# A change to a kernel

A Trainium2 kernel in raw Bass. Each change is traced through the code before it is run; then its result is given, and at the end why.

## The inputs

From the reference program:

~~~python
D_MODEL = 2048
BATCH = 1
SEQ = 512
DEPTH = 1
DEC_BATCH = 8
DEC_SEQ = 8
PAST_LEN = 4096
PAGE_SIZE = 128
D_MIX = D_MODEL
D_CONV = D_MIX // 2
CONV_W = 3
ML_HEADS = 4
ML_DV = (D_MIX // 2) // ML_HEADS
ML_DK = ML_DV // 2
ML_CHUNK = 64
D_FF = ((8 * D_MODEL + 3 * 256 - 1) // (3 * 256)) * 256
EPS = 1e-6
_SPLITS = (D_CONV, D_CONV, D_CONV,
           ML_HEADS * ML_DK, ML_HEADS * ML_DK, ML_HEADS * ML_DV, ML_HEADS * ML_DV,
           ML_HEADS, ML_HEADS)
N_IN = sum(_SPLITS)
_SPLIT_IDX = [sum(_SPLITS[: i + 1]) for i in range(len(_SPLITS) - 1)]
kernel_name = "hybrid_shortconv_mlstm_step"
_drawn_inputs = setup_inputs
def setup_inputs(seed: int = 0) -> dict:
    key = jax.random.key(seed)
    ks = jax.random.split(key, 24)
    nrm = jax.random.normal
    f32 = jnp.float32
    return {
        "x_prompt": nrm(ks[0], (BATCH, SEQ, D_MODEL), f32),
        "x_sample": nrm(ks[1], (DEC_BATCH, DEC_SEQ, D_MODEL), f32),
        "state_conv": nrm(ks[2], (DEPTH, DEC_BATCH, CONV_W - 1, D_CONV), f32),
        "state_mlstm_C": 0.3 * nrm(ks[3], (DEPTH, DEC_BATCH, ML_HEADS, ML_DK, ML_DV), f32),
        "state_mlstm_n": 0.5 * nrm(ks[4], (DEPTH, DEC_BATCH, ML_HEADS, ML_DK), f32),
        "state_mlstm_m": 0.5 * nrm(ks[5], (DEPTH, DEC_BATCH, ML_HEADS), f32),
        "norm1_g": 1.0 + 0.02 * nrm(ks[6], (DEPTH, D_MODEL), f32),
        "w_in": nrm(ks[7], (DEPTH, D_MODEL, N_IN), f32) * D_MODEL ** -0.5,
        "b_igate": -2.0 + 0.1 * nrm(ks[8], (DEPTH, ML_HEADS), f32),
        "b_fgate": jnp.linspace(3.0, 6.0, ML_HEADS, dtype=f32)[None] + 0.1 * nrm(ks[9], (DEPTH, ML_HEADS), f32),
        "conv_w": nrm(ks[10], (DEPTH, CONV_W, D_CONV), f32) * CONV_W ** -0.5,
        "conv_out_g": 1.0 + 0.02 * nrm(ks[11], (DEPTH, D_CONV), f32),
        "mlstm_out_g": 1.0 + 0.02 * nrm(ks[12], (DEPTH, ML_HEADS * ML_DV), f32),
        "w_out": nrm(ks[13], (DEPTH, D_MIX, D_MODEL), f32) * D_MIX ** -0.5,
        "norm2_g": 1.0 + 0.02 * nrm(ks[14], (DEPTH, D_MODEL), f32),
        "w_ffn_gate": nrm(ks[15], (DEPTH, D_MODEL, D_FF), f32) * D_MODEL ** -0.5,
        "w_ffn_up": nrm(ks[16], (DEPTH, D_MODEL, D_FF), f32) * D_MODEL ** -0.5,
        "w_ffn_down": nrm(ks[17], (DEPTH, D_FF, D_MODEL), f32) * D_FF ** -0.5,
        "final_norm_g": 1.0 + 0.02 * nrm(ks[18], (D_MODEL,), f32),
    }
def setup_inputs(seed=0):
    import zlib
    import numpy as np
    out = dict(_drawn_inputs(seed))
    spreads = {}
    factors = {'conv_out_g': 4.746, 'mlstm_out_g': 8.0, 'norm2_g': 4.59, 'final_norm_g': 2.839}
    for name, (base, spread) in spreads.items():
        noise = np.random.default_rng([zlib.crc32(name.encode()), seed]).standard_normal(out[name].shape)
        drawn = base * np.exp(spread * noise) if base else spread * noise
        out[name] = __import__('jax').numpy.asarray(drawn.astype(out[name].dtype))
    for name, factor in factors.items():
        out[name] = (out[name] * factor).astype(out[name].dtype)
    return out
~~~

## The kernel

This version passes the check below. Parts that the changes do not touch are left out, as marked.

~~~python
from contextlib import ExitStack
import concourse.bass as bass
from concourse import mybir
P = 128
ALU = mybir.AluOpType
ACT = mybir.ActivationFunctionType
F32 = mybir.dt.float32
F32R = mybir.dt.float32r
EPS = 1e-6
XTW = 96
BLK_A, BLK_B = 4, 6
ds = bass.ds
class Chain:
    def __init__(self, eng, sem):
        self.eng, self.sem, self.n, self.terms = eng, sem, 0, []
    def value(self):
        v = self.n
        for reg, per in self.terms:
            v = reg * per + v
        return v
    def link(self, ins):
        ins.then_inc(self.sem, 1)
        self.n += 1
        self.eng.wait_ge(self.sem, self.value())
    def enter(self, reg, per):
        self.terms.append((reg, per))
        return self.n
    def leave(self, start, times, what):
        _, per = self.terms.pop()
        assert self.n - start == per, f"{what}: {self.n - start} links in a round"
        self.n = start + per * times
def hybrid_trunk_step(nc, x_prompt, x_sample, state_conv, state_C, state_n, state_m, norm1_g, w_in,
# ... lines 33 to 35 left out
    TP, D = x_prompt.shape[1], x_prompt.shape[2]
    NB, TS = x_sample.shape[0], x_sample.shape[1]
    T = TP + NB * TS
    HT = T // 2
    KT = D // P
    H, DK, DV = state_C.shape[2:]
    CW, DC = conv_w.shape[1:]
    NG = DC // P
    GH = NG // H
    FF = w_gate.shape[2]
    FT = FF // P
    NCH = 4
    FC = FT // NCH
    CH = P
    NC = TP // CH
    SW = T - TP
    XT = T // XTW
    assert T % (2 * XTW) == 0 and DK == P and DV == 2 * P and FC * NCH == FT and GH == 2
    assert DC == KT * P // 2 and H * DV == DC and SW == 64 and NC * CH == TP and CW == 3
    COL_B, COL_C, COL_X = 0, DC, 2 * DC
    COL_Q = 3 * DC
    COL_K = COL_Q + H * DK
    COL_V = COL_K + H * DK
    COL_O = COL_V + H * DV
    COL_G = COL_O + H * DV
# ... lines 61 to 63 left out
    TILES_H = 6 + 3 * GH
    I_OUT = 1 + H * TILES_H
    I_FFN = I_OUT + KT
    PER_CH = 2 * FC + KT
    HALVES = tuple((n, a) for a in range(2) for n in (KT - 2, KT - 1))
    N_RES = KT - 2 + len(HALVES)
    XH = XT // 2
    K_FULL = (4, 4, 4, 4)
    K_DOWN = (3, 3, 3, 2)
    assert sum(K_FULL) == KT and sum(K_DOWN) == FC
    MIX_K = tuple(range(NG, KT)) + tuple(range(NG))
    X_PIECES = ((0, 2), (2, 2), (4, 4), (8, 4), (12, 4))
    SMALLS = 10
    SQ_ACT = 4
    X_LAST = {k0 + n - 1: b for b, (k0, n) in enumerate(X_PIECES)}
    assert sum(n for _, n in X_PIECES) == KT
    QS = float(DK) ** -0.5
    with ExitStack() as ctx:
        sem = lambda name: ctx.enter_context(nc.semaphore(name))
        used = [0]
        base = nc.sbuf_base + 31 & ~31
        def at(name, shape, dt, off):
            return nc.alloc_sbuf_tensor_at(name, shape, dt, offset=base + off)
        def nbytes(shape):
            n = 4
            for s in shape[1:]:
                n *= s
            return n + 31 & ~31
        def keep(name, shape, dt=F32):
            t = at(name, shape, dt, used[0])
            used[0] += nbytes(shape)
            return t
        TOK = [P, 2, HT]
# ... lines 97 to 114 left out
        XB = KT * T * 4
        def region(start):
            pos = [R0 + start]
            def take(name, shape, dt=F32):
                t = at(name, shape, dt, pos[0])
                pos[0] += nbytes(shape)
                assert base + pos[0] <= nc.sbuf_usable_end, (name, base + pos[0])
                return t
            take.pos = pos
            return take
# ... lines 125 to 200 left out
        ps = ctx.enter_context(nc.psum_tensor("ps", [P, 8, 512], F32))
# ... lines 202 to 249 left out
        def _(sp):
            def load(i, w_k, col, k_halves, first=False):
                for half, (k0, n) in enumerate(k_halves):
                    if not first:
                        sp.wait_ge(lo_done, 4 * (i - 2) + 2 * half + 2)
                        sp.sem_inc(halves_free, 1)
                    sp.dma_start(wraw[:, half, 0:n, :], w_k[:, ds(k0, n), ds(col, P)]).then_inc(raw_in[half], 16)
# ... lines 257 to 267 left out
            def head(h, first=False):
                i = h * TILES_H + 1
                cols = [h * DK + COL_Q, h * DK + COL_K, h * DV + COL_V, h * DV + (COL_V + P),
                        h * DV + COL_O, h * DV + (COL_O + P)]
                for g in range(GH):
                    cols += [h * (GH * P) + (c + g * P) for c in (COL_C, COL_X, COL_B)]
                for j, col in enumerate(cols):
                    load(i + j, w_in_k, col, full, first=first and j == 0)
                    if first and j == 0:
                        small_inputs()
            def small_inputs():
                def small(dst, src):
                    sp.dma_start(dst, src).then_inc(small_in, 16)
# ... lines 281 to 296 left out
            def chunk(c, downs):
                with sp.Fori(0, FC) as f:
                    i = c * PER_CH + f * 2 + I_FFN
                    load(i, w_gate_k, c * (FC * P) + f * P, full)
                    load(i + 1, w_up_k, c * (FC * P) + f * P, full)
                with sp.Fori(0, downs) as n:
                    i = c * PER_CH + n + (I_FFN + 2 * FC)
                    load(i, w_down_k, n * P, ((c * FC, 6), (c * FC + 6, 5)))
# ... lines 305 to 313 left out
            for t in range(XT):
                half, place = divmod(t, XH)
                if place == 1:
                    sp.wait_ge(ya_ready, half + 1)
# ... lines 318 to 326 left out
        def _(pe):
            def gemm(i, hi, lo, ks, sizes, parts, ready=None, between={}, halves=(0, 1)):
                pe.wait_ge(tile_read, i)
                where = [(out, j == 0, j == count - 1) for count, out in parts for j in range(count)]
# ... lines 331 to 352 left out
            def gates(k):
                pe.wait_ge(x_lo, k + 1)
                for moving in (xhi, xlo):
                    for a in range(2):
                        mm = pe.matmul(pair(0)[:, a, :], gw[:, k, :], moving[:, 2 * k + a, :],
                                       start=k == 0 and moving is xhi, stop=k == KT - 1 and moving is xlo)
                if k % 4 == 3:
                    mm.then_inc(w_used, 1)
# ... lines 361 to 390 left out
            def spread_rstd():
                pe.wait_ge(diag_ok, 1)
                for t in range(XT):
                    mm = one(ps[:, BLK_B + t // 3, (t % 3) * XTW:(t % 3 + 1) * XTW], ones[0:XTW, :], diag[:, t, :])
                mm.then_inc(rb_mm, 1)
            def gates_by_head():
                pe.wait_ge(lf_c_ok, 1)
                pe.wait_ge(rstd_ok, 1)
                for src, c0, bank in ((gate, 0, BLK_A), (col["lf"], 0, BLK_B)):
                    for t in range(XT):
                        mm = pe.transpose(ps[0:H, bank + t // 3, (t % 3) * XTW:(t % 3 + 1) * XTW],
                                          src[:, t, c0:c0 + H], ident[0:XTW, 0:XTW])
                mm.then_inc(gates_t, 1)
            def columns_l():
                pe.wait_ge(l_ok, 1)
                for c in range(NC + 1):
                    n = CH if c < NC else SW
                    mm = pe.transpose(ps[0:n, BLK_A, c * H:(c + 1) * H], row["l"][:, c * CH:c * CH + n],
                                      ident[0:H, 0:H])
                mm.then_inc(l_t, 1)
            heads = range(KT)
            def head_tile(h, j, between={}):
                i = h * TILES_H + 1 + j
                gemm(i, xhi, xlo, heads, K_FULL, [(KT, pair(1 + j))], between=between)
# ... lines 415 to 421 left out
                def tile(j, between={}):
                    head_tile(h, j, between)
# ... lines 424 to 443 left out
                def v_by_token(bank, src, done):
                    for c in range(NC + 1):
                        n = CH if c < NC else SW
                        b, col = (bank, c * P) if c < NC else (bank + 1, 0)
                        mm = pe.transpose(ps[0:n, b, col:col + P], src[:, c * CH:c * CH + n], ident[:])
                    mm.then_inc(done, 1)
# ... lines 450 to 491 left out
                    mm = one(ps[:, BLK_A + a, 0:HT], ones[:], kf[:, a, :])
                mm.then_inc(hs_mm, 1)
                tile(9)
                tile(10)
                tile(11)
                if not last:
                    head_tile(h + 1, 0)
                    head_tile(h + 1, 1)
            def tails_by_row():
                pe.wait_ge(tails_ok, 1)
                pe.transpose(ps[0:(NB + 1) * H, BLK_A + 1, 384:384 + P], n_out[:], ident[:])
                for g in range(NG):
                    b, c = BLK_B + g // 4, (g % 4) * P
                    mm = pe.transpose(ps[0:2 + 2 * NB, b, c:c + P], tails[:, g, :], ident[:])
                mm.then_inc(tail_mm, 1)
            with pe.Fori(0, H - 1) as h:
                round_of_head(h, False)
            round_of_head(H - 1, True)
            def conv_squares():
                pe.wait_ge(ssc_ok, 2 * H)
                pe.wait_ge(rows_out, 1)
                for a in range(2):
                    mm = one(ps[:, BLK_A + a, 0:HT], ones[:], ssq_c[:, a, :])
                mm.then_inc(ssc_mm, 1)
            def mix_ready(n):
                pe.wait_ge(mix_lo, n + 1)
                if n == NG:
                    pe.wait_ge(rows_out, 1)
            def out_tile(i, slot, between={}, ready=None):
                gemm(i, mixhi, mixlo, MIX_K, K_FULL, [(KT - NG, pair(slot)), (NG, conv_pair(slot))],
                     ready=ready, between=between)
            out_tile(I_OUT, I_OUT, {1: tails_by_row, NG + 1: conv_squares}, mix_ready)
            out_tile(I_OUT + 1, I_OUT + 1, {NG: lambda: pe.wait_ge(rc_in, 1)})
            with pe.Fori(1, KT // 2) as n2:
                for p in range(2):
                    out_tile(n2 * 2 + (I_OUT + p), I_OUT + p)
            def up_tile(i, p, between={}, ready=None):
                gemm(i, xhi, xlo, heads, K_FULL, [(KT, pair(I_FFN + p))], ready=ready, between=between)
            def up(i):
                for p in range(2):
                    up_tile(i + p, p)
            def down(i, c, slot, halves=(0, 1), between={}):
                def ready(n):
                    if n in (0, FC - 1):
                        pe.wait_ge(h_lo, c * FC + (FC - 1 if n == 0 else FC))
                gemm(i, hhi, hlo, range(FC), K_DOWN, [(FC, pair(slot))], ready=ready,
                     halves=halves, between=between)
            def norm_squares():
                pe.wait_ge(ss2_ok, KT)
                for a in range(2):
                    mm = one(ps[:, BLK_A + a, 0:HT], ones[:], ssq2[:, a, :])
                mm.then_inc(ss2_mm, 1)
            up_tile(I_FFN, 0, {8: norm_squares}, lambda n: pe.wait_ge(x1_lo, n + 1))
            up_tile(I_FFN + 1, 1)
            with pe.Fori(0, NCH - 1) as c:
                i0 = c * PER_CH + I_FFN
                with pe.Fori(1, FC) as f:
                    up(i0 + f * 2)
                with pe.Fori(0, KT // 2) as n2:
                    for p in range(2):
                        down(i0 + n2 * 2 + (2 * FC + p), c, I_FFN + p)
                up(i0 + PER_CH)
            i0 = I_FFN + (NCH - 1) * PER_CH
            with pe.Fori(1, FC) as f:
                up(i0 + f * 2)
            def turn(n, p, halves=(0, 1)):
                pe.wait_ge(zg_n, n + 1)
                if isinstance(n, int) and n < 2:
                    pass
                else:
                    pe.wait_ge(out_read, n - 1)
                for t in [a * XH + b for a in halves for b in range(XH)]:
                    src = zgn[:, p, t // 3, (t % 3) * XTW:(t % 3 + 1) * XTW]
                    mm = pe.transpose(ps[0:XTW, 4 + 2 * p + t // 3, (t % 3) * P:(t % 3 + 1) * P], src, ident[:])
                mm.then_inc(out_t, 1)
            i1 = i0 + 2 * FC
            down(i1, NCH - 1, I_FFN)
            down(i1 + 1, NCH - 1, I_FFN + 1)
            turn(0, 0)
            down(i1 + 2, NCH - 1, I_FFN)
            turn(1, 1)
            down(i1 + 3, NCH - 1, I_FFN + 1)
            with pe.Fori(2, KT // 2 - 1) as n2:
                turn(n2 * 2 - 2, 0)
                down(n2 * 2 + i1, NCH - 1, I_FFN)
                turn(n2 * 2 - 1, 1)
                down(n2 * 2 + (i1 + 1), NCH - 1, I_FFN + 1)
            def result_squares(a):
                pe.wait_ge(ssf_ok, KT + 2 * a)
                for t in range(a * XH, (a + 1) * XH):
                    mm = one(ps[0:XTW, 2 - 2 * a, t:t + 1], ssq_f[:, a, (t - a * XH) * XTW:(t - a * XH + 1) * XTW],
                             ones[:, 0:1])
                mm.then_inc(rf_mm, 1)
            def turn_half(j):
                turn(KT - 2 + j, j % 2, (HALVES[j][1],))
            def down_half(j, between={}):
                down(i1 + KT - 2 + j, NCH - 1, I_FFN + j, (HALVES[j][1],), between)
            def first_half_done():
                turn_half(1)
                result_squares(0)
            turn(KT - 4, 0)
            down_half(0)
            turn(KT - 3, 1)
            down_half(1)
            turn_half(0)
            down_half(2, {6: first_half_done})
            down_half(3, {6: lambda: turn_half(2)})
            turn_half(3)
            result_squares(1)
        @block.scalar
        def _(act):
            def hi(i, q, sizes=K_FULL, gain=None):
                s0, n = sum(sizes[2 * (q // 2):q]), sizes[q]
                if gain is None:
                    act.wait_ge(raw_in[q // 2], i * 16)
                else:
                    act.wait_ge(gained, gain)
                act.wait_ge(w_used, 4 * (i - 1) + q + 1)
                act.activation(whi[:, q, 0:n, :], wraw[:, q // 2, s0:s0 + n, :], ACT.Copy).then_inc(hi_done, 1)
            act.dma_start(g1_rows[:], norm1_g.rearrange("l (k p) -> (l k) p", p=P)).then_inc(g1_in, 16)
            act.dma_start(gw_raw[:], w_in_k[:, :, COL_G:COL_G + 2 * H]).then_inc(gw_in, 16)
            act.wait_ge(ident_ok, 2)
            act.activation(rstd_col[:, 0:1], ident[:, 0:1], ACT.Copy)
            act.wait_ge(gw_g, 1)
            act.activation(gw[:, :, 0:2 * H], gw_raw[:], ACT.Copy).then_inc(gw_hi, 1)
            def square(b, t):
                k0, n = X_PIECES[b]
                x = xtok[:, t, k0 * P:(k0 + n) * P]
                act.activation(x, x, ACT.Square, accum_out=ss_part[:, t, b:b + 1]).then_inc(ss_ok, 1)
            squares = []
            for k in range(KT):
                p0 = 2 * (k % 3 + 1)
                act.wait_ge(xt_done, k + 1)
                act.activation(xhi[:, 2 * k:2 * k + 2, :], ps[:, p0:p0 + 2, 0:HT], ACT.Copy).then_inc(x_hi, 1)
                if k in X_LAST:
                    squares += [(X_LAST[k], t) for t in range(SQ_ACT)]
                if squares:
                    square(*squares.pop(0))
                if k in (KT - 4, KT - 2):
                    q = (k - (KT - 4)) // 2
                    hi(1, q, gain=q + 1)
            for b, t in squares:
                square(b, t)
            hi(1, 2, gain=3)
            hi(1, 3, gain=4)
            act.wait_ge(rb_rec, 1)
            act.activation(rstd_col[0:XTW, :], ss_col[0:XTW, :], ACT.Sqrt).then_inc(rstd_c_ok, 1)
            hi(2, 0, gain=5)
            act.wait_ge(ax_ok, 1)
            act.activation(col["e"][:], col["ax"][:], ACT.Exp, scale=-1.0).then_inc(e_ok, 1)
            act.wait_ge(u_ok, 1)
            act.activation(col["ln"][:], col["u"][:], ACT.Ln).then_inc(ln_ok, 1)
            hi(2, 1, gain=6)
            act.wait_ge(m_ok, 1)
            act.activation(rows[64:64 + H, :], row["m"][:], ACT.Exp, scale=-1.0).then_inc(rows_ok, 1)
            hi(2, 2, gain=7)
            hi(2, 3, gain=8)
            act.wait_ge(pre_ok, 1)
            act.activation(rows[32:32 + H, :], row["pre"][:], ACT.Exp).then_inc(rows_ok, 1)
            act.wait_ge(rows_ok, 2)
            hi(3, 0, gain=9)
            act.activation(rows_hi[:], rows[:], ACT.Copy).then_inc(rows_hi_ok, 1)
            hi(3, 1, gain=10)
            hi(3, 2, gain=11)
            act.dma_start(p_m.rearrange("l b h -> h (l b)"), m_out[:, 0:1]).then_inc(small_out, 16)
            act.dma_start(s_m.rearrange("l b h -> (l h) b"), m_out[:, 1:1 + NB], allow_slow_non_contiguous=True).then_inc(small_out, 16)
            def load_state(h):
                act.dma_start(cs[:], state_C[0, :, ds(h, 1)].rearrange("b h k v -> k (b h) v")).then_inc(cs_in, 16)
            load_state(0)
            hi(3, 3, gain=12)
            def mix_high(n):
                k = MIX_K[n]
                act.activation(mixhi[:, 2 * k:2 * k + 2, :], mixf[:, 2 * k:2 * k + 2, :],
                               ACT.Copy).then_inc(mix_hi, 1)
            def round_of_head(h, last):
                i = h * TILES_H + 1
                hv = h + 1
                def quarter(j, q):
                    n = i + (j + 1)
                    if last and j == TILES_H - 1:
                        out_hi(0, q)
                    else:
                        hi(n, q, gain=4 * (n - 1) + q + 1)
                act.wait_ge(bc_mm, hv)
                for c in range(NC):
                    act.activation(wgt[:, c, :], side(BLK_A)[:, c * CH:(c + 1) * CH], ACT.Exp,
                                   bias=colh[:, c:c + 1])
                act.activation(wgt[0:SW, NC, 0:SW], ps[0:SW, BLK_A + 3, 0:SW], ACT.Exp,
                               bias=colh[0:SW, NC:NC + 1]).then_inc(w_exp, 1)
                for j in (2, 3, 4):
                    for q in range(4):
                        quarter(j, q)
                for o in range(2):
                    quarter(5 + o, 0)
                    quarter(5 + o, 1)
                    act.wait_ge(tile_read, i + (4 + o + 2))
                    act.activation(so[:, o], so[:, o], ACT.Sigmoid).then_inc(so_ok, 1)
                    quarter(5 + o, 2)
                    quarter(5 + o, 3)
                act.wait_ge(state_ok, hv)
                act.dma_start(p_C[0, 0, ds(h, 1)].rearrange("h k v -> (h k) v"),
                              cst[:, NC - 1, 0:DV]).then_inc(c_out, 16)
                quarter(7, 0)
                quarter(7, 1)
                quarter(7, 2)
                quarter(7, 3)
                quarter(8, 0)
                act.wait_ge(h_ok, hv)
                act.activation(kf[:], h0[:], ACT.Square)
                act.activation(qf[:], h1[:], ACT.Square).then_inc(hsq_ok, 1)
                quarter(8, 1)
                quarter(8, 2)
# ... lines 704 to 738 left out
                act.activation(sqy[:], mixf[:, ds(h * 4 + 2, 2), :], ACT.Square).then_inc(ysq_ok, 1)
                if last:
                    mix_high(15)
                else:
                    act.wait_ge(c_out, h * 32 + 32)
                    load_state(h + 1)
                    for j in (12, 13):
                        for q in range(4):
                            quarter(j, q)
            def out_hi(n, q):
                if q < 2:
                    hi(n + I_OUT, q)
                else:
                    hi(n + I_OUT, q, gain=n * 2 + (4 * (I_OUT - 1) + q - 1))
            with act.Fori(0, H - 1) as h:
                round_of_head(h, False)
            round_of_head(H - 1, True)
            act.wait_ge(rows_out, 1)
            act.dma_start(s_n.rearrange("l b h d -> (l b h) d"), n_rows[0:NB * H, :]).then_inc(small_out, 16)
            act.dma_start(p_n.rearrange("l b h d -> (l b h) d"), n_rows[NB * H:(NB + 1) * H, :]).then_inc(small_out, 16)
            act.dma_start(p_conv.rearrange("l b r d -> (l b r) d"), conv_rows[0:2, :]).then_inc(small_out, 16)
            act.dma_start(s_conv.rearrange("l b r d -> (l b r) d"), conv_rows[2:, :]).then_inc(small_out, 16)
            def out_tile(n, nxt):
                for q in range(4):
                    nxt(q)
                act.wait_ge(x1_ok, n + 1)
                act.activation(xhi[:, ds(n * 2, 2), :], x1[:], ACT.Copy).then_inc(x1_hi, 1)
                act.activation(sq2[:], x1[:], ACT.Square).then_inc(x1_sq, 1)
            GB = 4 * (I_OUT - 1) + 2 * KT
            def ffn_gain(c, f, p, q):
                return GB + c * (8 * FC) + f * 8 + (4 * p + q + 1)
            for q in range(4):
                out_hi(1, q)
            act.wait_ge(rc_in, 1)
            act.activation(rh[:], rh[:], ACT.Sqrt).then_inc(rc_ok, 1)
            out_tile(0, lambda q: None)
            with act.Fori(1, KT - 1) as n:
                out_tile(n, lambda q: out_hi(n + 1, q))
            out_tile(KT - 1, lambda q: hi(I_FFN, q, gain=GB + q + 1))
            for q in range(2):
                hi(I_FFN + 1, q, gain=ffn_gain(0, 0, 1, q))
            act.wait_ge(r2_in, 1)
            act.activation(rstd[:], rstd[:], ACT.Sqrt).then_inc(r2_ok, 1)
            hi(I_FFN + 1, 2, gain=ffn_gain(0, 0, 1, 2))
            hi(I_FFN + 1, 3, gain=ffn_gain(0, 0, 1, 3))
            def up(c, f, i, nxt, begun=False):
                if not begun:
                    for q in range(4):
                        hi(i + 1, q, gain=ffn_gain(c, f, 1, q))
                act.wait_ge(tile_read, i + 2)
                act.activation(sact[:], gact[:], ACT.Sigmoid).then_inc(s_ok, 1)
                for q in range(4):
                    nxt(q)
                act.wait_ge(tile_read, i + 3)
                act.activation(hhi[:, ds(f * 2, 2), :], hf[:], ACT.Copy).then_inc(h_hi, 1)
            def up_phase(c, i0, begun=False):
                up(c, 0, i0, lambda q: hi(i0 + 2, q, gain=ffn_gain(c, 1, 0, q)), begun)
                with act.Fori(1, FC - 1) as f:
                    up(c, f, i0 + f * 2, lambda q: hi(i0 + f * 2 + 2, q, gain=ffn_gain(c, f + 1, 0, q)))
                i = i0 + 2 * (FC - 1)
                up(c, FC - 1, i, lambda q: hi(i + 2, q, K_DOWN))
            def chunk(c, first):
                i0 = c * PER_CH + I_FFN
                up_phase(c, i0, first)
                with act.Fori(0, KT - 1) as n:
                    for q in range(4):
                        hi(i0 + n + (2 * FC + 1), q, K_DOWN)
                for q in range(4):
                    hi(i0 + PER_CH, q, gain=ffn_gain(c + 1, 0, 0, q))
            chunk(0, True)
            with act.Fori(1, NCH - 1) as c:
                chunk(c, False)
            c, i0 = NCH - 1, I_FFN + (NCH - 1) * PER_CH
            up_phase(c, i0)
            def last_down(n, p, nxt, halves=slice(0, 2)):
                nxt()
                act.wait_ge(tile_read, n + (i1 + 2))
                act.activation(sqf[:, halves], zf[:, p, halves], ACT.Square).then_inc(z_sq, 1)
            def put(n, p, tile=None, halves=(0, 1)):
                act.wait_ge(out_t, n + 1)
                col = ds((n if tile is None else tile) * P, P)
                for b in halves:
                    ins = act.activation(otok[:, 3 * b:3 * b + 3, col],
                                         ps[0:XTW, 4 + 2 * p + b, 0:3 * P].rearrange("p (c f) -> p c f", f=P),
                                         ACT.Copy)
                ins.then_inc(out_read, 1)
            i1 = i0 + 2 * FC
            def all_hi(i):
                for q in range(4):
                    hi(i, q, K_DOWN)
            last_down(0, 0, lambda: all_hi(i1 + 1))
            last_down(1, 1, lambda: all_hi(i1 + 2))
            put(0, 0)
            last_down(2, 0, lambda: all_hi(i1 + 3))
            with act.Fori(1, KT // 2 - 2) as m:
                last_down(m * 2 + 1, 1, lambda: all_hi(m * 2 + (i1 + 2)))
                put(m * 2 - 1, 1)
                last_down(m * 2 + 2, 0, lambda: all_hi(m * 2 + (i1 + 3)))
                put(m * 2, 0)
            last_down(KT - 3, 1, lambda: all_hi(i1 + KT - 2))
            put(KT - 5, 1)
            def half_step(j, nxt):
                last_down(KT - 2 + j, j % 2, nxt, slice(HALVES[j][1], HALVES[j][1] + 1))
            def put_half(j):
                put(KT - 2 + j, j % 2, HALVES[j][0], (HALVES[j][1],))
            def scale_half(a):
                act.wait_ge(rf_in, a + 1)
                c = ss_col[0:XTW, a * XH:(a + 1) * XH]
                act.activation(c, c, ACT.Sqrt).then_inc(rf_ok, 1)
                act.wait_ge(rf_ok, a + 1)
                t = a * XH + 1
                act.mul(otok[:, t, :], otok[:, t, :], ss_col[0:XTW, t:t + 1]).then_inc(ya_ready, 1)
            half_step(0, lambda: all_hi(i1 + KT - 1))
            put(KT - 4, 0)
            half_step(1, lambda: all_hi(i1 + KT))
            put(KT - 3, 1)
            i = i1 + KT + 1
            hi(i, 0, K_DOWN)
            put_half(0)
            hi(i, 1, K_DOWN)
            hi(i, 2, K_DOWN)
            put_half(1)
            scale_half(0)
            half_step(2, lambda: hi(i, 3, K_DOWN))
            half_step(3, lambda: None)
            put_half(2)
            put_half(3)
            scale_half(1)
            act.wait_ge(small_out, 16 * 6)
        @block.gpsimd
        def _(pool):
            pool.memset(ident[:], 0.0).then_inc(ident_ok, 1)
            pool.wait_ge(ident_ok, 1)
            pool.affine_select(out=ident[:], in_=ident[:], compare_op=ALU.not_equal, fill=1.0, base=0,
                               pattern=[[-1, P]], channel_multiplier=1).then_inc(ident_ok, 1)
            for h in range(H):
                pool.wait_ge(w_exp, h + 1)
                wp = wgt[:, 0:NC, :]
                pool.affine_select(out=wp, in_=wp, compare_op=ALU.is_ge, fill=0.0, base=0,
                                   pattern=[[0, NC], [1, CH]], channel_multiplier=-1)
                ws = wgt[0:SW, NC, 0:SW].rearrange("p (b t) -> p b t", t=TS)
                pool.affine_select(out=ws, in_=ws, compare_op=ALU.is_ge, fill=0.0, base=0,
                                   pattern=[[TS, NB], [1, TS]], channel_multiplier=-1).then_inc(pool_chain, 1)
                pool.wait_ge(pool_chain, h + 1)
                pool.affine_select(out=ws, in_=ws, compare_op=ALU.is_ge, fill=0.0, base=0,
                                   pattern=[[-TS, NB], [0, TS]], channel_multiplier=1).then_inc(w_masked, 1)
                pool.wait_ge(state_ok, h + 1)
                pool.tensor_copy(qn[:, 0:CH], wgt[:, 0, :])
                pool.tensor_tensor(qn[:, CH:TP].rearrange("p (c t) -> p c t", t=CH),
                                   qn[:, CH:TP].rearrange("p (c t) -> p c t", t=CH), wgt[:, 1:NC, :], ALU.add)
                pool.tensor_tensor(qn[0:SW, TP:T], qn[0:SW, TP:T], wgt[0:SW, NC, 0:SW], ALU.add).then_inc(den_ok, 1)
                pool.wait_ge(hsq_ok, h + 1)
                pool.tensor_tensor(kf[:], kf[:], qf[:], ALU.add).then_inc(hsum_ok, 1)
        @block.vector
        def _(dve):
            chain = Chain(dve, dve_chain)
            LINKS = {"head": 32, "out": 4, "up": 2, "chunk": 2 * FC}
            link = chain.link
            tt, ts, stt = dve.tensor_tensor, dve.tensor_scalar, dve.scalar_tensor_tensor
            def gain(i, q, col):
                dve.wait_ge(raw_in[q // 2], i * 16)
                w = wraw[:, q // 2, 4 * (q % 2):4 * (q % 2) + 4, :]
                g = vecs[:, col + 4 * q:col + 4 * q + 4].unsqueeze(2).to_broadcast([P, 4, P])
                tt(w, w, g, ALU.mult).then_inc(gained, 1)
            def low(i, q, sizes=K_FULL):
                s0, n = sum(sizes[2 * (q // 2):q]), sizes[q]
                dve.wait_ge(hi_done, 4 * (i - 1) + q + 1)
                tt(wlo[:, q, 0:n, :], wraw[:, q // 2, s0:s0 + n, :], whi[:, q, 0:n, :].bitcast(F32),
                   ALU.subtract).then_inc(lo_done, 1)
            def split(i, q, col=None, sizes=K_FULL):
                if col is not None:
                    if q == 0:
                        gain(i, 0, col)
                    if q < 3:
                        gain(i, q + 1, col)
                low(i, q, sizes)
            def split_out(i, q):
                if q in (1, 2):
                    gain(i, q + 1, V_MIX - NG)
                low(i, q)
            def tile_done(i):
                dve.wait_ge(w_used, 4 * i + 4)
            def to_rms(out, total, n):
                link(ts(out, total, 1.0 / n, EPS, ALU.mult, ALU.add))
            link(dve.memset(gw[:].bitcast(F32), 0.0))
            dve.memset(ones[:], 1.0)
            dve.wait_ge(g1_t, 1)
            dve.tensor_copy(vecs[:, V_G1:V_G1 + KT], ps[:, 0, 0:KT]).then_inc(tile_read, 1)
            dve.wait_ge(tile_read, 1)
            dve.wait_ge(gw_in, 16)
            g1 = vecs[:, V_G1:V_G1 + KT].unsqueeze(2).to_broadcast([P, KT, 2 * H])
            tt(gw_raw[:], gw_raw[:], g1, ALU.mult).then_inc(gw_g, 1)
            dve.wait_ge(gw_hi, 1)
            tt(gw[:, :, 2 * H:4 * H], gw_raw[:], gw[:, :, 0:2 * H].bitcast(F32), ALU.subtract).then_inc(gw_lo, 1)
            dve.memset(ssq_c[:], 0.0)
            def square(b, t):
                k0, n = X_PIECES[b]
                x = xtok[:, t, k0 * P:(k0 + n) * P]
                return stt(x, x, 1.0, x, ALU.mult, ALU.mult, accum_out=ss_part[:, t, b:b + 1])
            squares = []
            for k in range(KT):
                p0 = 2 * (k % 3 + 1)
                dve.wait_ge(x_hi, k + 1)
                tt(xlo[:, 2 * k:2 * k + 2, :], ps[:, p0:p0 + 2, 0:HT],
                   xhi[:, 2 * k:2 * k + 2, :].bitcast(F32), ALU.subtract).then_inc(x_lo, 1)
                if k in X_LAST:
                    squares += [(X_LAST[k], t) for t in range(SQ_ACT, XT)]
                if squares and k % 2:
                    square(*squares.pop(0))
                if k in (KT - 4, KT - 2):
                    split(1, (k - (KT - 4)) // 2, V_G1)
            for b, t in squares:
                ins = square(b, t)
            link(ins)
            tile_done(0)
            dve.tensor_copy(zg[:], pair(0)[0:4 * H]).then_inc(tile_read, 1)
            split(1, 2, V_G1)
            split(1, 3, V_G1)
            dve.wait_ge(ss_ok, len(X_PIECES) * SQ_ACT)
            link(dve.tensor_reduce(ss_col[0:XTW, :], ss_part[:], mybir.AxisListType.X, ALU.add))
            to_rms(ss_col[0:XTW, :], ss_col[0:XTW, :], D)
            dve.reciprocal(ss_col[0:XTW, :], ss_col[0:XTW, :]).then_inc(rb_rec, 1)
            dve.wait_ge(rstd_c_ok, 1)
            for t in range(XT):
                ins = ts(diag[:, t, :], ident[0:XTW, 0:XTW], rstd_col[0:XTW, t:t + 1], None, ALU.mult)
            ins.then_inc(diag_ok, 1)
            dve.wait_ge(zg_t, 1)
            dve.wait_ge(small_in, 16 * SMALLS)
            link(dve.tensor_copy(zc[:], ps[0:XTW, BLK_A, 0:XT * 4 * H].rearrange("p (t c) -> p t c", c=4 * H)))
            link(tt(gate[:], zc[:, :, 0:2 * H], zc[:, :, 2 * H:4 * H], ALU.add))
            link(tt(gate[:], gate[:], rstd_col[0:XTW, :].unsqueeze(2).to_broadcast([XTW, XT, 2 * H]), ALU.mult))
            link(tt(gate[:], gate[:], bias_c[:].unsqueeze(1).to_broadcast([XTW, XT, 2 * H]), ALU.add))
            f = gate[:, :, H:2 * H]
# ... lines 972 to 974 left out
            dve.wait_ge(e_ok, 1)
            ts(r["u"][:], r["e"][:], 1.0, None, ALU.add).then_inc(u_ok, 1)
            dve.wait_ge(u_ok, 1)
            link(ts(r["d"][:], r["u"][:], 1.0, None, ALU.subtract))
            link(ts(r["z"][:], r["d"][:], 0.0, None, ALU.is_equal))
            link(tt(r["d"][:], r["d"][:], r["z"][:], ALU.add))
            link(dve.reciprocal(r["rec"][:], r["d"][:]))
# ... lines 982 to 1032 left out
            def head_columns(h):
                for s in range(3):
                    dve.tensor_copy(sel[:, s, :], ident[:, ds(h + 32 * s, 1)].to_broadcast([P, P]))
                dve.tensor_copy(gml[:], vecs[:, ds(h * 2 + (V_MIX + NG), 2)])
                dve.tensor_copy(colh[:, 0:NC], colall[:, 0:NC, ds(h, 1)].rearrange("p c h -> p (c h)"))
                dve.tensor_copy(colh[0:SW, NC:NC + 1], colall[0:SW, NC, ds(h, 1)]).then_inc(sel_ok, 1)
# ... lines 1039 to 1044 left out
            def round_of_head(h, last):
                i = h * TILES_H + 1
                hv = h + 1
                def quarter(j, q):
                    n = i + (j + 1)
                    if last and j == TILES_H - 1:
                        split_out(n, q)
                    else:
                        split(n, q, V_G1)
                def done(j):
                    tile_done(i + j)
                def evac(ins):
                    ins.then_inc(tile_read, 1)
# ... lines 1058 to 1076 left out
                for c in range(NC):
                    ts(kt[:, c, :], ps[:, BLK_B, c * P:(c + 1) * P], wgt[:, c, CH - 1:CH], None, ALU.mult)
                dve.tensor_copy(wlast[:], wgt[0:SW, NC, TS - 1:SW:TS])
                dve.tensor_copy(kt[0:SW, NC, :], ps[0:SW, BLK_B + 1, 0:P]).then_inc(kt_ok, 1)
# ... lines 1081 to 1088 left out
                def v_evac(half, bank, ok):
                    cols = slice(half * P, (half + 1) * P)
                    dve.tensor_copy(vt[:, 0:NC, cols], ps[:, bank, :].rearrange("p (c v) -> p c v", v=P))
                    dve.tensor_copy(vt[0:SW, NC, cols], ps[0:SW, bank + 1, 0:P]).then_inc(ok, 1)
# ... lines 1093 to 1108 left out
                def early(n0, n1):
                    if last:
                        for n in range(n0, n1):
                            mix_low(n)
                def sum_squares():
                    tt(ssq_c[:], ssq_c[:], sqy[:], ALU.add).then_inc(ssc_ok, 1)
                def conv_columns(g):
                    for w in range(CW):
                        dve.tensor_copy(taps[:, w:w + 1], vecs[:, ds(h * 2 + (V_CW + w * NG + g), 1)])
                    link(dve.tensor_copy(cstate[:], conv_state[:, ds(h * 2 + g, 1), :].rearrange("p g r -> p (g r)")))
                def conv_gate(j):
                    done(j)
                    evac(tt(cg[:], pair(1 + j), rstd[:], ALU.mult))
                    dve.wait_ge(tile_read, i + (j + 2))
                    link(tt(cg[:], cg[:], rstd[:], ALU.mult))
# ... lines 1124 to 1127 left out
                def add_tap(dst, src, w):
                    link(stt(dst, src, taps[:, w:w + 1], dst, ALU.mult, ALU.add))
                def conv_input(j):
                    done(j)
                    evac(tt(u[:], pair(1 + j), cg[:], ALU.mult))
                    dve.wait_ge(tile_read, i + (j + 2))
                def conv_sum(g):
                    link(ts(cf, uf, taps[:, 2:3], None, ALU.mult))
                    add_tap(cf[:, 1:TP], uf[:, 0:TP - 1], 1)
                    add_tap(cf[:, 2:TP], uf[:, 0:TP - 2], 0)
# ... lines 1138 to 1150 left out
                def conv_out(j, g):
                    done(j)
                    evac(tt(mixf[:, ds(h * 4 + 2 * g, 2), :], pair(1 + j), cv[:], ALU.mult))
# ... lines 1154 to 1168 left out
                for c in range(1, NC):
                    ins = ts(qn[:, c * CH:(c + 1) * CH], qa[:, c * CH:(c + 1) * CH], cst[:, c - 1, DV:DV + 1],
                             None, ALU.mult)
                ins.then_inc(state_ok, 1)
                quarter(6, 2)
                for b in range(NB):
                    ts(vb[:, b, :], vt[0:SW, NC, 0:DV], wlast[:, b:b + 1], None, ALU.mult)
                conv_gate(6)
                quarter(6, 3)
# ... lines 1178 to 1258 left out
            def mix_low(n):
                k = MIX_K[n]
                dve.wait_ge(mix_hi, n + 1)
                tt(mixlo[:, 2 * k:2 * k + 2, :], mixf[:, 2 * k:2 * k + 2, :],
                   mixhi[:, 2 * k:2 * k + 2, :].bitcast(F32), ALU.subtract).then_inc(mix_lo, 1)
            def rows_from_psum():
                dve.wait_ge(tail_mm, 1)
                dve.tensor_copy(n_rows[:], ps[0:(NB + 1) * H, BLK_A + 1, 384:384 + P])
                dve.tensor_copy(conv_rows[:], side(BLK_B, DC)[0:2 + 2 * NB]).then_inc(rows_out, 1)
            LINKS_H = LINKS["head"]
# ... lines 1269 to 1285 left out
            def out_tile(n, parity, nxt):
# ... lines 1287 to 1301 left out
                dve.wait_ge(ss2_ok, n + 1)
            out_tile(0, I_OUT, lambda q: None)
            out_tile(1, I_OUT + 1, lambda q: split_out(I_OUT + 2, q))
            with dve.Fori(1, KT // 2 - 1) as n2:
                start = chain.enter(n2 - 1, LINKS["out"])
                for p in range(2):
                    n = n2 * 2 + p
                    out_tile(n, I_OUT + p, lambda q: split_out(n + (I_OUT + 1), q))
                chain.leave(start, KT // 2 - 2, "out")
            out_tile(KT - 2, I_OUT, lambda q: split_out(I_OUT + KT - 1, q))
            out_tile(KT - 1, I_OUT + 1, lambda q: split(I_FFN, q, V_G2))
            split(I_FFN + 1, 0, V_G2)
            dve.wait_ge(ss2_mm, 1)
            to_rms(rstd[:], side_halves(BLK_A), D)
            dve.reciprocal(rstd[:, 0, :], rstd[:, 0, :])
            split(I_FFN + 1, 1, V_G2)
            dve.reciprocal(rstd[:, 1, :], rstd[:, 1, :]).then_inc(r2_in, 1)
            split(I_FFN + 1, 2, V_G2)
            dve.wait_ge(r2_ok, 1)
            def up(c, f, i, nxt, begun=False):
                if not begun:
                    for q in range(3):
                        split(i + 1, q, V_G2)
                tile_done(i)
                tt(gact[:], pair(I_FFN), rstd[:], ALU.mult).then_inc(tile_read, 1)
                split(i + 1, 3, V_G2)
                nxt(0)
                dve.wait_ge(s_ok, c * FC + (f + 1))
                link(tt(sact[:], sact[:], gact[:], ALU.mult))
                link(tt(sact[:], sact[:], rstd[:], ALU.mult))
                nxt(1)
                nxt(2)
                tile_done(i + 1)
                tt(hf[:], pair(I_FFN + 1), sact[:], ALU.mult).then_inc(tile_read, 1)
                nxt(3)
                dve.wait_ge(h_hi, c * FC + (f + 1))
                f_n = ds(f * 2, 2)
                tt(hlo[:, f_n, :], hf[:], hhi[:, f_n, :].bitcast(F32), ALU.subtract).then_inc(h_lo, 1)
            def up_phase(c, i0, begun=False):
                up(c, 0, i0, lambda q: split(i0 + 2, q, V_G2), begun)
                with dve.Fori(1, FC - 1) as f:
                    start = chain.enter(f - 1, LINKS["up"])
                    up(c, f, i0 + f * 2, lambda q: split(i0 + f * 2 + 2, q, V_G2))
                    chain.leave(start, FC - 2, "up")
                i = i0 + 2 * (FC - 1)
                up(c, FC - 1, i, lambda q: split(i + 2, q, sizes=K_DOWN))
            def down(n, i, parity, first, nxt):
                for q in range(3):
                    nxt(q)
                tile_done(i)
                a = acc[:, ds(n * 2, 2), :]
                if first:
                    tt(gact[:], pair(parity), xhi[:, ds(n * 2, 2), :].bitcast(F32), ALU.add).then_inc(tile_read, 1)
                    dve.wait_ge(tile_read, i + 2)
                    tt(a, gact[:], xlo[:, ds(n * 2, 2), :].bitcast(F32), ALU.add)
                else:
                    tt(a, pair(parity), a, ALU.add).then_inc(tile_read, 1)
                nxt(3)
            def chunk(c, first):
                i0 = c * PER_CH + I_FFN
                up_phase(c, i0, first)
                i1 = i0 + 2 * FC
                with dve.Fori(0, KT // 2 - 1) as n2:
                    for p in range(2):
                        down(n2 * 2 + p, i1 + n2 * 2 + p, I_FFN + p, first,
                             lambda q: split(i1 + n2 * 2 + (p + 1), q, sizes=K_DOWN))
                down(KT - 2, i1 + (KT - 2), I_FFN, first, lambda q: split(i1 + (KT - 1), q, sizes=K_DOWN))
                down(KT - 1, i1 + (KT - 1), I_FFN + 1, first, lambda q: split(i0 + PER_CH, q, V_G2))
            dve.wait_ge(small_out, 16 * 6)
            chunk(0, True)
            with dve.Fori(1, NCH - 1) as c:
                start = chain.enter(c - 1, LINKS["chunk"])
                chunk(c, False)
                chain.leave(start, NCH - 2, "chunk")
            c, i0 = NCH - 1, I_FFN + (NCH - 1) * PER_CH
            i1 = i0 + 2 * FC
            up_phase(c, i0)
            link(dve.memset(ssq_f[:], 0.0))
            def last_down(n, p, nxt=None, tile=None, a=None, before=None):
                if nxt:
                    for q in range(3):
                        nxt(q)
                if before:
                    before()
                tile_done(n + i1)
                n_col = n if tile is None else tile
                h = slice(0, 2) if a is None else slice(a, a + 1)
                both = ds(n_col * 2, 2) if a is None else slice(2 * n_col + a, 2 * n_col + a + 1)
                tt(zf[:, p, h], pair(I_FFN + p)[:, h], acc[:, both, :], ALU.add).then_inc(tile_read, 1)
                dve.wait_ge(tile_read, n + (i1 + 2))
                if not (isinstance(n, int) and n < 2):
                    dve.wait_ge(out_t, n - 1)
                ts(zgn[:, p, h], zf[:, p, h], vecs[:, ds(n_col + V_GF, 1)], None, ALU.mult).then_inc(zg_n, 1)
                if nxt:
                    nxt(3)
                dve.wait_ge(z_sq, n + 1)
                tt(ssq_f[:, h], ssq_f[:, h], sqf[:, h], ALU.add).then_inc(ssf_ok, 1)
                dve.wait_ge(ssf_ok, n + 1)
            for n in range(2):
                last_down(n, n, lambda q: split(i1 + n + 1, q, sizes=K_DOWN))
            with dve.Fori(1, KT // 2 - 1) as m:
                for p in range(2):
                    last_down(m * 2 + p, p, lambda q: split(m * 2 + (i1 + p + 1), q, sizes=K_DOWN))
            def rms_half(a):
                dve.wait_ge(rf_mm, a + 1)
                c = ss_col[0:XTW, a * XH:(a + 1) * XH]
                to_rms(c, ps[0:XTW, 2 - 2 * a, a * XH:(a + 1) * XH], D)
                dve.reciprocal(c, c).then_inc(rf_in, 1)
            def scale_half(a):
                dve.wait_ge(rf_ok, a + 1)
                dve.wait_ge(out_read, KT + 2 * a)
                for t in (a * XH, a * XH + 2):
                    ts(otok[:, t, :], otok[:, t, :], ss_col[0:XTW, t:t + 1], None, ALU.mult).then_inc(yd_ready, 1)
            def half_step(j, before=None):
                n = KT - 2 + j
                nxt = (lambda q: split(i1 + n + 1, q, sizes=K_DOWN)) if j < 3 else None
                last_down(n, j % 2, nxt, HALVES[j][0], HALVES[j][1], before)
            half_step(0)
            half_step(1)
            half_step(2, lambda: rms_half(0))
            half_step(3, lambda: scale_half(0))
            rms_half(1)
            scale_half(1)
_INS = ["x_prompt", "x_sample", "state_conv", "state_mlstm_C", "state_mlstm_n", "state_mlstm_m",
        "norm1_g", "w_in", "b_igate", "b_fgate", "conv_w", "conv_out_g", "mlstm_out_g", "w_out",
        "norm2_g", "w_ffn_gate", "w_ffn_up", "w_ffn_down", "final_norm_g"]
def kernel(**inputs):
    import numpy as _np
    import concourse.bacc as _bacc
    from concourse import mybir as _mybir
    from concourse.bass_utils import run_bass_kernel_spmd as _run
    xp, xs = inputs["x_prompt"].shape, inputs["x_sample"].shape
    _, nb, heads, dk, dv = inputs["state_mlstm_C"].shape
    taps, dc = inputs["conv_w"].shape[1:]
    out_shapes = [xp, xs, (1, 1, taps - 1, dc), (1, 1, heads, dk, dv), (1, 1, heads, dk), (1, 1, heads),
                  (1, nb, taps - 1, dc), (1, nb, heads, dk, dv), (1, nb, heads, dk), (1, nb, heads)]
    nc = _bacc.Bacc("TRN2", target_bir_lowering=False, num_devices=1)
    arrays, args = {}, []
    for name in _INS:
        a = _np.ascontiguousarray(inputs[name])
        arrays[f"in_{name}_dram"] = a
        args.append(nc.dram_tensor(f"in_{name}_dram", a.shape, _mybir.dt.from_np(a.dtype), kind="ExternalInput").ap())
    for i, shape in enumerate(out_shapes):
        args.append(nc.dram_tensor(f"out_{i}_dram", shape, _mybir.dt.float32, kind="ExternalOutput").ap())
    hybrid_trunk_step(nc, *args)
    r = _run(nc, [arrays], core_ids=[0])
    return tuple(r.results[0][f"out_{i}_dram"] for i in range(len(out_shapes)))
~~~

## The check

Each version is built for the chip and then run in the instruction-level simulator with its race detector on. The run must end, and the outputs must be finite and agree with the reference within bounds. A version can fail by a data race, a semaphore race, a deadlock, NaN or inf, wrong values, a read of memory that it has not written, or a refusal by the build. The simulator fills memory that was never written with NaN and refuses most reads of bytes that still belong to an earlier tile.

## Change 1, to the kernel above

~~~diff
--- before.py
+++ after.py
@@ -594,8 +594,8 @@
             turn(KT - 3, 1)
             down_half(1)
             turn_half(0)
-            down_half(2, {6: first_half_done})
-            down_half(3, {6: lambda: turn_half(2)})
+            down_half(2, {9: first_half_done})
+            down_half(3, {8: lambda: turn_half(2)})
             turn_half(3)
             result_squares(1)
         @block.scalar
@@ -841,10 +841,11 @@
                 last_down(KT - 2 + j, j % 2, nxt, slice(HALVES[j][1], HALVES[j][1] + 1))
             def put_half(j):
                 put(KT - 2 + j, j % 2, HALVES[j][0], (HALVES[j][1],))
-            def scale_half(a):
+            def root_half(a):
                 act.wait_ge(rf_in, a + 1)
                 c = ss_col[0:XTW, a * XH:(a + 1) * XH]
                 act.activation(c, c, ACT.Sqrt).then_inc(rf_ok, 1)
+            def scale_middle(a):
                 act.wait_ge(rf_ok, a + 1)
                 t = a * XH + 1
                 act.mul(otok[:, t, :], otok[:, t, :], ss_col[0:XTW, t:t + 1]).then_inc(ya_ready, 1)
@@ -858,12 +859,15 @@
             hi(i, 1, K_DOWN)
             hi(i, 2, K_DOWN)
             put_half(1)
-            scale_half(0)
-            half_step(2, lambda: hi(i, 3, K_DOWN))
+            hi(i, 3, K_DOWN)
+            root_half(0)
+            half_step(2, lambda: None)
+            scale_middle(0)
+            put_half(2)
             half_step(3, lambda: None)
-            put_half(2)
             put_half(3)
-            scale_half(1)
+            root_half(1)
+            scale_middle(1)
             act.wait_ge(small_out, 16 * 6)
         @block.gpsimd
         def _(pool):
@@ -1407,10 +1411,10 @@
                 c = ss_col[0:XTW, a * XH:(a + 1) * XH]
                 to_rms(c, ps[0:XTW, 2 - 2 * a, a * XH:(a + 1) * XH], D)
                 dve.reciprocal(c, c).then_inc(rf_in, 1)
-            def scale_half(a):
+            def scale_half(a, places=(0, 2)):
                 dve.wait_ge(rf_ok, a + 1)
                 dve.wait_ge(out_read, KT + 2 * a)
-                for t in (a * XH, a * XH + 2):
+                for t in [a * XH + b for b in places]:
                     ts(otok[:, t, :], otok[:, t, :], ss_col[0:XTW, t:t + 1], None, ALU.mult).then_inc(yd_ready, 1)
             def half_step(j, before=None):
                 n = KT - 2 + j
@@ -1418,8 +1422,11 @@
                 last_down(n, j % 2, nxt, HALVES[j][0], HALVES[j][1], before)
             half_step(0)
             half_step(1)
-            half_step(2, lambda: rms_half(0))
-            half_step(3, lambda: scale_half(0))
+            half_step(2)
+            rms_half(0)
+            scale_half(0, (0,))
+            half_step(3)
+            scale_half(0, (2,))
             rms_half(1)
             scale_half(1)
 _INS = ["x_prompt", "x_sample", "state_conv", "state_mlstm_C", "state_mlstm_n", "state_mlstm_m",
~~~

### Trace

1. The hunks, in diff order.
   - PE: `down_half(2, {9: first_half_done})` and `down_half(3, {8: ...turn_half(2)})` move the `between` keys from 6. They touch PSUM banks 4 to 7 through `turn` and bank `2 - 2a` through `result_squares`, with `out_t` and `rf_mm`.
   - ACT helpers: `scale_half` is split into `root_half` (waits `rf_in`, Sqrt on `ss_col`, increments `rf_ok`) and `scale_middle` (waits `rf_ok`, scales one `otok` token group, increments `ya_ready`).
   - ACT tail: the order becomes `hi(i, 3)`, `root_half(0)`, `half_step(2)`, `scale_middle(0)`, `put_half(2)`, `half_step(3)`, `put_half(3)`, `root_half(1)`, `scale_middle(1)`.
   - DVE helper: `scale_half(a, places=(0, 2))` takes a choice of token groups of `otok`.
   - DVE tail: `half_step(2)` loses its `before`; `rms_half(0)` and `scale_half(0, (0,))` follow it, then `half_step(3)`, `scale_half(0, (2,))`, `rms_half(1)`, `scale_half(1)`.

2. Numbers for the tail. KT = 16. D_FF = 22 * 256 = 5632, so FT = 44 and FC = 11; `K_DOWN` is (3, 3, 3, 2). `HALVES` is (14,0), (15,0), (14,1), (15,1). Half step j has n = 14 + j, thus 14, 15, 16, 17, and uses weight tile `i1 + 14 + j`. On ACT, `i = i1 + KT + 1` is tile `i1 + 17`, that of j = 3.

3. First hunk: do keys 9 and 8 still name a step of the gemm? A down tile has 11 k-steps, numbered 0 to 10 by `where`, so both numbers lie within it. The body that reads `between` is left out. Printed uses such as `{1: tails_by_row, NG + 1: conv_squares}` show that keys need not fall on a quarter boundary. Nothing printed speaks against 9 or 8.

4. Can PE pass `first_half_done` at step 9 of `down_half(2)`? `turn_half(1)` is `turn(15, 1, (0,))`. It waits for `zg_n` 16, which DVE reaches in `half_step(1)`, and for `out_read` 14, which ACT reaches with `put(13, 1)`. `result_squares(0)` waits for `ssf_ok` 16, which comes at the end of DVE `half_step(1)` after `z_sq` 16. ACT gives that `z_sq` in its `half_step(1)`. All of these come before the reordered part, so PE does get through and can finish tile `i1 + 16`.

5. ACT up to the new line. `hi(i, 0)`, `hi(i, 1)` and `hi(i, 2)` wait for `w_used` of quarters 0 to 2 of tile `i1 + 16`, that is k-steps 0 to 8. The waits of key 9 are met independently by step 4. `put_half(0)` waits for `out_t` 15, given by `turn_half(0)` before `down_half(2)`. `put_half(1)` waits for `out_t` 16, given inside `down_half(2)`. The moved `hi(i, 3, K_DOWN)` waits for `w_used` `4 * (i - 1) + 4`, the end of tile `i1 + 16`. PE reaches that without anything more from ACT, so ACT arrives at `root_half(0)`.

6. `root_half(0)` begins with `act.wait_ge(rf_in, a + 1)`, so with a = 0 it needs `rf_in` at 1. Who increments `rf_in`? The printed writer is in `rms_half`: `dve.reciprocal(c, c).then_inc(rf_in, 1)`. The first such call is `rms_half(0)`, and in the new DVE order it stands after the whole of `half_step(2)`. The old order called it as `before`, ahead of `tile_done`, inside that half step.

7. Can DVE finish `half_step(2)` while ACT waits there? It is `last_down(16, 0, nxt, 14, 1, None)`.
   - `nxt(0)` to `nxt(2)` need `hi_done` for quarters 0 to 2 of tile `i1 + 17`; ACT has issued those before `root_half(0)`.
   - `tile_done(16 + i1)` needs the end of tile `i1 + 16`; reached by step 5.
   - `tile_read` is raised by the instruction just above its wait, and `out_t` 15 is present, so `zg_n` becomes 17.
   - `nxt(3)` needs `hi_done` of quarter 3, given by the moved `hi(i, 3)`.
   - Then comes `dve.wait_ge(z_sq, n + 1)`, that is `z_sq` >= 17.

8. The count of `z_sq`. ACT raises it once per `last_down`, at `act.activation(sqf[:, halves], ...).then_inc(z_sq, 1)`. The calls run n = 0, 1, 2; then m = 1 to 5 gives n = 3 to 12; then n = 13; then `half_step(0)` and `half_step(1)` give n = 14 and 15. That is 16 increments. The seventeenth belongs to ACT `half_step(2, lambda: None)`, placed after `root_half(0)`.

9. The circle closes. ACT stands at `rf_in` >= 1 and has not issued the square that raises `z_sq` to 17. DVE stands at `z_sq` >= 17 and has not issued `rms_half(0)`, which raises `rf_in` to 1. A wait on an engine's own stream holds everything after it, and each engine has one program counter, so neither can pass. PE cannot help: it increments neither semaphore, and `rf_mm` is already at 1 from `result_squares(0)`. The left-out portions belong to earlier phases, and the two tail increments are printed.

10. The remaining places, briefly. PE goes on into `down_half(3)`, whose lows are ready after `nxt(3)`. At key 8, `turn_half(2)` needs `zg_n` 17, which is present, and `out_read` 15, which `put_half(0)` supplied, so PE can finish that tile. It then runs into `turn_half(3)`, which needs `zg_n` 18 and waits for DVE. The sync queue needs `ya_ready` 1 at `place == 1`, which `scale_middle(0)` would raise after the blocked point.

11. Is there an earlier data fault? The moved `hi(i, 3)` writes `whi` quarter 3 only behind its `w_used` wait, so the previous use is over. Splitting the `otok` scaling matters only after `rf_ok`, which is never raised in this run. No new access before the blocked point lacks a printed wait.

12. Weighing. The ACT and DVE cycle does not depend on timing and is met on every schedule that reaches the tail; no fault precedes it in the changed code. The forecast is a deadlock: ACT in `root_half(0)` on `rf_in`, DVE in `half_step(2)` on `z_sq` 17.

Verdict before the run: it deadlocks (chance of passing: 2 in 100).

### Result

The version deadlocked.

~~~text
DeadlockException: Deadlock detected!
simulate(): machine quiescent with 14 timeline(s) still parked — deadlock:
  Core 0: ACT waits for DVE, DVE waits for ACT.
  The program has branches, so an instruction said to be still to come may never run.
  Core 0: ACT is stuck at I-7687 (Activation, kernel.py:847): rf_in (Sem202) is 0 and must be >= 1. DVE I-10394 (Reciprocal, kernel.py:1413) would add 1, but comes 3 instructions after I-10389, where DVE is stuck; 1 more instruction would add to it.
  Core 0
~~~

## Trying a fix

Step 9 found it: ACT's I-7687 is the `rf_in` wait of `root_half(0)`; DVE's I-10394 is the reciprocal of `rms_half(0)`, behind I-10389, likely the `z_sq` wait. The message is cut there. ACT must square before it waits; swapping two ACT lines keeps DVE's new order.

~~~diff
--- before.py
+++ after.py
@@ -861,6 +861,6 @@
             put_half(1)
             hi(i, 3, K_DOWN)
+            half_step(2, lambda: None)
             root_half(0)
-            half_step(2, lambda: None)
             scale_middle(0)
             put_half(2)
~~~

ACT's `half_step(2)` needs only `tile_read`, which DVE raises before its `z_sq` wait. The square gives `z_sq` 17, DVE reaches `rms_half(0)`, and `rf_in` 1 releases the root. `out_read` is already 16 for `scale_half(0, (0,))`; `put_half(2)` gets `out_t` 17 from key 8. The second half has its square before `root_half(1)`. The left-out gemm body and the sync queue's waits are the remaining risk, a small one. Chance of passing: 90 in 100.

The patched version passed the check.

The pass confirms that the cycle is gone in the simulator; the patched version was not run on a chip. The patch cures the fault, giving up only a root ahead of ACT's third half square. The kernel before the change shows another place: DVE's reciprocal ahead of its `z_sq` wait. Keys 9 and 8 were not tested alone. "I-7687 is the `rf_in` wait": the message names an Activation, the Sqrt held by that wait.

## Why change 1 failed

The deciding rule comes from the code: a producer may not stand behind a wait that its own consumer satisfies only after receiving what it produces.

ACT also took the root before `half_step(2)` in the kernel before the change. DVE's `half_step(2, lambda: rms_half(0))` protected it, running the reciprocal as `before`, ahead of the `z_sq` wait.

A chip would hang too (not run): the Trainium skill's page "Debugging Trainium Hangs" lists an unsatisfiable set of semaphore waits as a cause.

The trace in hindsight. The forecast of the trace was right. Steps 6 to 9 decided it, and they hold but for one sentence of step 9, "The left-out portions belong to earlier phases". The left-out body of `gemm` also runs in `down_half`, and left-out lines 318 to 324 of the sync queue stand in its final loop over `XT`. The cycle stands all the same: the message names two writers of `rf_in` in all, I-10394 and one more.

Steps 3 to 5 rest on the left-out `gemm` for where keys 8 and 9 fire and when `w_used` rises. Step 10 rests on a left-out sync line: the printed `sp.wait_ge(ya_ready, half + 1)` applies at `place == 1`, and what `place == 0` waits for is not printed.

The result settles that ACT reached `root_half(0)`, which step 5 had derived. The patched version keeps the moved keys, and they pass the simulator together with the rest of the change.

To carry over. When a call that raises a semaphore is moved later in its engine's stream, list the waits it now stands behind and check that none needs an increment that comes, on any engine, only after a wait for this call's signal.
